# A change to a kernel

A Trainium2 kernel in raw Bass. Each change is traced through the code before it is run; then its result is given, and at the end why.

## The inputs

From the reference program:

~~~python
D_MODEL = 1024
BATCH = 1
SEQ = 256
DEPTH = 2
A_HEADS = 8
A_HEAD_DIM = 64
A_LATENT = 128
IDX_HEADS = 8
IDX_DIM = 32
TOPK_MAX = 256
Q_BLOCK = 128
R_HEADS = 4
R_DK = 128
R_DV = 128
R_CHUNK = 128
CONV_WIDTH = 31
P_HEADS = 8
P_NKEYS = 128
P_EXPERTS = P_NKEYS * P_NKEYS
P_QDIM = 256
P_TOPK = 16
P_TOKEN_BLOCK = 128
EPS = 1e-6
IN_SIZES = (A_HEADS * A_HEAD_DIM,
            A_LATENT,
            IDX_HEADS * IDX_DIM,
            IDX_DIM,
            IDX_HEADS,
            R_HEADS * R_DK,
            R_HEADS * R_DK,
            R_HEADS * R_DV,
            R_HEADS * R_DV)
W_IN_COLS = sum(IN_SIZES)
MIX_WIDTH = A_HEADS * A_HEAD_DIM + R_HEADS * R_DV
kernel_name = 'hybrid_dsa_retention_conformer_peer'
_drawn_inputs = setup_inputs
def setup_inputs(seed: int = 0) -> dict:
    key = jax.random.key(seed)
    ks = iter(jax.random.split(key, 32))
    n_even = (DEPTH + 1) // 2
    n_odd = DEPTH // 2
    D = D_MODEL
    def nrm(shape, scale):
        return jax.random.normal(next(ks), shape, jnp.float32) * scale
    def gain(shape):
        return 1.0 + nrm(shape, 0.01)
    return {
        'x': nrm((BATCH, SEQ, D), 1.0),
        'mix_norm_e': gain((n_even, D)),
        'w_in': nrm((n_even, D, W_IN_COLS), D ** -0.5),
        'kv_norm': gain((n_even, A_LATENT)),
        'w_uk': nrm((n_even, A_HEADS, A_LATENT, A_HEAD_DIM), A_HEAD_DIM ** -0.5),
        'w_uv': nrm((n_even, A_HEADS, A_LATENT, A_HEAD_DIM), A_LATENT ** -0.5),
        'w_o': nrm((n_even, MIX_WIDTH, D), MIX_WIDTH ** -0.5),
        'mix_norm_o': gain((n_odd, D)),
        'conv_w1': nrm((n_odd, D, 2 * D), D ** -0.5),
        'conv_b1': nrm((n_odd, 2 * D), 0.01),
        'conv_dw': nrm((n_odd, CONV_WIDTH, D), CONV_WIDTH ** -0.5),
        'conv_dw_b': nrm((n_odd, D), 0.01),
        'conv_ln_g': gain((n_odd, D)),
        'conv_ln_b': nrm((n_odd, D), 0.01),
        'conv_w2': nrm((n_odd, D, D), D ** -0.5),
        'conv_b2': nrm((n_odd, D), 0.01),
        'ffn_norm': gain((DEPTH, D)),
        'peer_wq': nrm((DEPTH, D, P_HEADS * P_QDIM), D ** -0.5),
        'peer_keys': nrm((DEPTH, 2, P_NKEYS, P_QDIM // 2), (P_QDIM // 2) ** -0.5),
        'peer_u': nrm((DEPTH, P_EXPERTS, D), D ** -0.5),
        'peer_v': nrm((DEPTH, P_EXPERTS, D), D ** -0.5),
        'final_norm': gain((D,)),
    }
def setup_inputs(seed=0):
    import zlib
    import numpy as np
    out = dict(_drawn_inputs(seed))
    spreads = {}
    factors = {'kv_norm': 8.0,
     'mix_norm_o': 8.0,
     'conv_b1': 8.0,
     'conv_dw_b': 5.412,
     'conv_ln_g': 8.0,
     'conv_ln_b': 8.0,
     'conv_b2': 7.175,
     'ffn_norm': 8.0,
     'peer_wq': 3.087,
     'peer_keys': 3.084,
     'peer_u': 3.387,
     'peer_v': 3.053,
     'final_norm': 5.512}
    for name, (base, spread) in spreads.items():
        noise = np.random.default_rng([zlib.crc32(name.encode()), seed]).standard_normal(out[name].shape)
        drawn = base * np.exp(spread * noise) if base else spread * noise
        out[name] = __import__('jax').numpy.asarray(drawn.astype(out[name].dtype))
    for name, factor in factors.items():
        out[name] = (out[name] * factor).astype(out[name].dtype)
    return out
~~~

## The kernel

This version passes the check below. Parts that the changes do not touch are left out, as marked.

~~~python
import concourse.bass as bass
from concourse import mybir
from contextlib import ExitStack
import numpy as np
P = 128
D = 1024
KD = D // P
TILES = 2
SEQ = TILES * P
LAYERS = 2
A_HEADS, A_DIM, LATENT = 8, 64, 128
I_HEADS, I_DIM = 8, 32
TOPK = SEQ // 4
R_HEADS, R_D = 4, 128
TAPS = 31
HIST = TAPS - 1
P_HEADS, P_TOP = 8, 16
PICKS = P_HEADS * P_TOP
# ... lines 19 to 27 left out
C_RG = C_RV + R_HEADS * R_D
C_END = C_RG + R_HEADS * R_D
W_PARTS = [(C_CKV, C_RQ), (C_QA, C_CKV), (C_RQ, C_RK), (C_RK, C_RV), (C_RV, C_RG), (C_RG, C_END)]
# ... lines 31 to 37 stand in the diff
TAKEN = -(2.0 ** 127)
OFF = -1e30
LOWEST = -3e38
# ... lines 41 to 50 left out
CP_DW, CP_BA, CP_BG, CP_DWB, CP_G, CP_B = 0, KD * TAPS, KD * TAPS + KD, KD * TAPS + 2 * KD, KD * TAPS + 3 * KD, KD * TAPS + 4 * KD
CP = CP_B + KD
def hybrid_decoder_trunk_kernel(nc, x, gains, w_in, kv_norm, uk_t, uv_w, w_o, rot, decay,
# ... lines 54 to 64 left out
    with ctx:
        def sb(name, shape, dt=f32):
            return ctx.enter_context(nc.sbuf_tensor(name, shape, dt))
        def sem(name):
            return ctx.enter_context(nc.semaphore(name))
        ring = sb("ring", [P, RING, 2 * D])
        x_tok = sb("x_tok", [P, TILES, D])
        h_tok = sb("h_tok", [P, TILES, D])
        h_t = sb("h_t", [P, KD, P])
        gain = sb("gain", [P, 2, D])
        wbuf = sb("wbuf", [P, WBUF, KD, WCOLS])
        conv_buf = sb("conv_buf", [P, KD * (HIST + P) + KD * P])
        glu = conv_buf[:, 0:KD * (HIST + P)].rearrange("p (k c) -> p k c", k=KD)
        y_t = conv_buf[:, KD * (HIST + P):].rearrange("p (k c) -> p k c", k=KD)
        z_t = h_t
        chan_sb = sb("chan_sb", [P, CP])
        gate_sig = sb("gate_sig", [P, 4, P])
        rstd_y = sb("rstd_y", [P, P])
        mean_w = sb("mean_w", [P, P])
        ident = sb("ident", [P, P])
        iota16 = sb("iota16", [P, P_TOP])
        eps = sb("eps", [P, 1])
        keys_sb = sb("keys_sb", [P, LAYERS, 2, P])
        q_t = sb("q_t", [P, 2, 2 * P])
        top_v = sb("top_v", [P, 2, 2, P_TOP])
        top_i = sb("top_i", [P, 2, 2, P_TOP], u32)
        rest = sb("rest", [P, 2, 2, P])
        best_v = sb("best_v", [P, 2, P_TOP])
        best_i = sb("best_i", [P, 2, P_TOP], u32)
        best_ab = sb("best_ab", [P, 2, 2, P_TOP], u32)
        onehot = sb("onehot", [P, 2, 2, P_TOP, P_TOP])
        e12 = sb("e12", [P, 2, 2, P_TOP])
        lead = sb("lead", [P, 2, P_TOP])
        expo = sb("expo", [P, 2, P_TOP])
        expo_sum = sb("expo_sum", [P, 2])
        gates = sb("gates", [P, TILES, PICKS])
        eidx = sb("eidx", [P, TILES, PICKS], u32)
        idx_now = sb("idx_now", [P, 2, RING], u32)
# ... lines 103 to 109 stand in the diff
        ring_flat = ring[:, :, :].rearrange("p r c -> p (r c)")
        at = [0]
        def in_ring(*dims):
# ... lines 113 to 118 left out
        w_part = [in_ring(KD, b - a) for a, b in W_PARTS]
# ... lines 120 to 127 left out
        assert at[0] <= KD * (C_RQ - C_CKV)
        decay_sb = [wbuf[:, 0, :, :].rearrange("p k c -> p (k c)")[:, 0:R_HEADS * P].rearrange("p (h c) -> p h c", h=R_HEADS)]
        at[0] = KD * (C_RQ - C_CKV)
        ql_t = [h_tok[:, 0, :], in_ring(A_HEADS * P)]
        logit.append(in_ring(A_HEADS * SEQ))
        assert at[0] <= KD * (C_RQ - C_CKV + C_CKV)
        part = KD * R_HEADS * R_D
        in_use = {(w_end - n * part) // (2 * D): job for n, job in ((4, ("rq", 1)), (2, ("rv", 1)), (1, ("rg", 1)), (0, None))}
# ... lines 136 to 151 left out
        score = in_ring(TILES, SEQ)
        decay_sb.append(ring_flat[:, dead_at:dead_at + R_HEADS * 2 * P].rearrange("p (h c) -> p h c", h=R_HEADS))
        assert at[0] <= RING * 2 * D, at[0]
# ... lines 155 to 161 stand in the diff
        ckv_raw = in_diag[:, 3 * SEQ:3 * SEQ + TILES * LATENT].rearrange("p (t c) -> p t c", t=TILES)
        mask = gate_sig[:, :, :].rearrange("p k c -> p (k c)").rearrange("p (t c) -> p t c", t=TILES)
        best8 = rstd_y[:, 0:8]
# ... lines 165 to 172 left out
        c_root = rstd_y[:, 114:116]
        c_rstd = rstd_y[:, 116:118]
        side = ctx.enter_context(nc.psum_tensor("side", [P, 4, 512], f32))
# ... lines 176 to 184 stand in the diff
        const_ready = sem("const_ready")
        gain_loaded = [sem(f"gain_loaded{i}") for i in range(2)]
        norm_root, h_ready, h_t_ps, h_t_ready = sem("norm_root"), sem("h_ready"), sem("h_t_ps"), sem("h_t_ready")
        x_ready = sem("x_ready")
        bias_added = sem("bias_added")
        proj_ps = sem("proj_ps")
        proj_read = [sem(f"proj_read{b}") for b in range(4)]
        ckv_root, c_ready = sem("ckv_root"), sem("c_ready")
        idx_ps, rel_ready, score_ready, causal_ready = sem("idx_ps"), sem("rel_ready"), sem("score_ready"), sem("causal_ready")
        taken_ready, mask_ready = sem("taken_ready"), sem("mask_ready")
        rot_ready = sem("rot_ready")
        ki_copied = sem("ki_copied")
        rg_sig = sem("rg_sig")
        ret_s_ps, ret_s_ready, ret_ps = sem("ret_s_ps"), sem("ret_s_ready"), sem("ret_ps")
        gn_var, gn_rooted, b_ready, b_t_ps, b_t_ready = sem("gn_var"), sem("gn_rooted"), sem("b_ready"), sem("b_t_ps"), sem("b_t_ready")
        ql_ps, ql_ready = sem("ql_ps"), sem("ql_ready")
        logit_ps, logit_ready, expo_ready, prob_ready = sem("logit_ps"), sem("logit_ready"), sem("attn_exp"), sem("prob_ready")
        p_t_ps, p_t_ready, o_ps, o_ready, a_ps, a_ready = (sem(n) for n in ("p_t_ps", "p_t_ready", "o_ps", "o_ready", "a_ps", "a_ready"))
        wo_ps = sem("wo_ps")
        w_loaded = [sem(f"w_loaded{i}") for i in range(WBUF)]
        q_ps, q_t_ready, s_ps, s_read, topk_on = sem("q_ps"), sem("q_t_ready"), sem("s_ps"), sem("s_read"), sem("topk_on")
# ... lines 206 to 212 stand in the diff
        w2_ps = sem("w2_ps")
        stored = sem("stored")
        block = ctx.enter_context(nc.Block())
        retention_ps = [side[:, 0:2, :], pm[:, 512:1536].rearrange("p (b c) -> p b c", b=2)]
        retained_ps = [side_flat[:, 1024:1536], pm[:, 1536:2048]]
        b_t_at = [side_flat[:, 0:512], pm[:, 0:512]]
        absorbed_ps = [side[:, 0:2, :], pm[:, 1024:2048].rearrange("p (b c) -> p b c", b=2)]
        logits_at = [side_flat[:, 0:A_HEADS * P], pm[:, 0:A_HEADS * SEQ]]
# ... lines 221 to 227 stand in the diff
            return (h % 2) * 2 + h // 2
        PROJ = [("ckv", 0, 0), ("ckv", 1, 0), ("qi", 0, 0), ("ki", 0, 0), ("qi", 1, 0), ("ki", 1, 0), ("qa", 0, 1), ("c_t", 0, 0),
# ... lines 230 to 234 left out
        def _(sp):
            for t in range(TILES):
                sp.dma_start(x_tok[:, t, :], x[t * P:(t + 1) * P, :]).then_inc(x_loaded[t], 16)
                if t == 0:
                    sp.dma_start(gain[:, 0, :], gains[0:1, :].broadcast_to([P, D])).then_inc(gain_loaded[0], 16)
# ... lines 240 to 249 left out
            def load_gain(kind, e):
# ... lines 251 to 256 left out
                sp.dma_start(gain[:, g % 2, :], row.broadcast_to([P, D])).then_inc(gain_loaded[g % 2], 16)
            def multiplied(n):
                if n < 4:
                    return wo_ps, n + 1
                if n < W_PHASE[1]:
                    kinds = (["q"] * 2 + ["q", "q", "o", "o"] * 2 + ["q"] * 2)[:n - 4 + 1]
                    return (q_ps, kinds.count("q")) if kinds[-1] == "q" else (wo_ps, 4 + kinds.count("o"))
# ... lines 264 to 266 left out
                for t, first in enumerate(W_CONV):
                    if first <= n < first + KD:
                        return pw_ps, t * KD + n - first + 1
                    if first + KD <= n < first + KD + 4:
                        return w2_ps, t * 4 + n - first - KD + 1
            def load_chunks(view, first, end, start=0):
                for c in range(start, end):
# ... lines 274 to 278 left out
                    sp.dma_start(wbuf[:, n % WBUF, :, :], view[:, :, c * WCOLS:(c + 1) * WCOLS]) \
# ... lines 280 to 294 left out
            load_chunks(w1_v, W_CONV[0], KD)
            load_gain("norm", 5)
            load_chunks(w2_v, W_CONV[0] + KD, 4)
# ... lines 298 to 301 left out
            load_chunks(w1_v, W_CONV[1], KD)
            load_gain("norm", 7)
            load_chunks(w2_v, W_CONV[1] + KD, 4)
# ... lines 305 to 312 left out
        def _(pool):
            pool.memset(ident[:, :], 1.0)
            pool.memset(mean_w[:, :], 1.0 / D)
            pool.memset(eps[:, :], EPS)
            pool.iota(iota16[:, :], [[1, P_TOP]], base=0, channel_multiplier=0,
                      allow_small_or_imprecise_dtypes=True).then_inc(const_ready, 1)
# ... lines 319 to 324 stand in the diff
                last = pool.tensor_copy(ki_w[:, k, :].rearrange("p (g c) -> p g c", g=4),
                                        w_part[0][:, k, c0:c0 + I_DIM].unsqueeze(1).broadcast_to([P, 4, I_DIM]))
# ... lines 327 to 333 left out
            def gathers(p):
                layer, t = p // 2, p % 2
                rounds = PICKS // RING
                with pool.Fori(0, rounds // 2) as i:
# ... lines 338 to 351 stand in the diff
                                    pool.wait_ge(proj_ps, job_of(*in_use[r]) + 1)
                                else:
                                    pool.wait_ge(b_t_ready, 2)
                            if r >= AHEAD:
                                pool.wait_ge(gathered[r - AHEAD], i * 32 + 16 * (r0 + 1))
                            elif p or half:
                                pool.wait_ge(gathered[r - AHEAD + RING], i * 32 + 16 * r0)
                            pool.sem_inc(may_gather, 1)
                            pool.indirect_dma_start(ring[:, r, :], None, table[layer],
                                                    bass.IndirectOffsetOnAxis(idx_now[:, half, r:r + 1], 0)) \
# ... lines 362 to 366 left out
        def _(act):
            def norm(e):
# ... lines 369 to 371 left out
                else:
                    act.wait_ge(x_ready, X_OF_NORM[e])
                act.activation(h_tok[:, t, :], x_tok[:, t, :], ACT.Square, accum_out=ss[:, e:e + 1])
                act.drain()
                act.activation(root[:, e:e + 1], ss[:, e:e + 1], ACT.Sqrt, bias=eps[:, :], scale=1.0 / D).then_inc(norm_root, 1)
            def keep_h_t(e, dst):
                act.wait_ge(h_t_ps, e + 1)
                act.copy(dst, norm_at(e).rearrange("p (k c) -> p k c", k=KD)).then_inc(h_t_ready, 1)
            act.wait_ge(const_ready, 2)
# ... lines 381 to 384 left out
            def read(kind, t):
                n = job_of(kind, t)
                act.wait_ge(proj_ps, n + 1)
                return pm[:, (n % 4) * 512:(n % 4) * 512 + 512], proj_read[n % 4]
            def columns(t):
                return slice(t * P, (t + 1) * P)
# ... lines 391 to 404 left out
            def relu_index(t):
                s = P * (t + 1)
                act.wait_ge(idx_ps, t + 1)
                act.activation(rel[t].rearrange("p (a c) -> p a c", a=4), side[:, :, 0:2 * s], ACT.Relu).then_inc(rel_ready, 1)
# ... lines 409 to 414 left out
            def gate_of_retention(t):
                n = job_of("rg", t)
                act.wait_ge(proj_ps, n + 1)
                act.activation(rg[:, t, :], pm[:, (n % 4) * 512:(n % 4) * 512 + 512], ACT.Sigmoid).then_inc(rg_sig, 1)
            def root_of_group_norm(t):
                g = slice(t * R_HEADS, (t + 1) * R_HEADS)
# ... lines 421 to 470 left out
            def expert_round(p, i, between=None):
                t = p % 2
                for b in range(RING // BATCH):
                    n0 = p * PICKS + b * BATCH
                    c = slice(b * BATCH, (b + 1) * BATCH)
                    act.wait_ge(dots_ready, i * RING + (n0 + BATCH))
                    act.activation(ge[:, c], hb[:, c], ACT.Gelu)
                    act.drain()
                    for j in range(BATCH):
                        r = b * BATCH + j
                        last = act.activation(act_v[:, r:r + 1], ge[:, r:r + 1], ACT.Copy,
                                              scale=gates[:, t, ds(i * RING + r, 1)])
                    last.then_inc(act_ready, BATCH)
                    act.drain()
# ... lines 485 to 491 stand in the diff
                act.drain()
            def gate_of_glu(t, n):
# ... lines 494 to 500 stand in the diff
                act.activation(z_t[:, :, :], y_t[:, :, :], ACT.Square).then_inc(ysq_ready, 1)
            def conv_root(t):
                act.wait_ge(var_ps, t + 1)
                act.activation(rstd_y[:, :], pm[:, P:2 * P], ACT.Sqrt, bias=eps[:, :]).then_inc(root_ready, 1)
            def conv_swish(t):
                act.wait_ge(u_ready, t + 1)
                act.activation(z_t[:, :, :], y_t[:, :, :], ACT.Sigmoid).then_inc(zsig_ready, 1)
            def conv_beside(t, i, b):
                if (i, b) in CONV_GATES:
                    gate_of_glu(t, CONV_GATES.index((i, b)))
                elif (i, b) == (3, 0):
# ... lines 512 to 517 stand in the diff
            keep_query(0, 0, 0)
            keep_probs(1)
            gate_exps(0, 0, (0,))
# ... lines 521 to 560 left out
        def _(dve):
            def norm(e):
# ... lines 563 to 565 left out
                dve.drain()
                g = GAIN_LOADS.index(("norm", SAME_GAIN.get(e, e)))
                dve.wait_ge(gain_loaded[g % 2], 16 * (g // 2 + 1))
                dve.scalar_tensor_tensor(out=h_tok[:, t, :], in0=x_tok[:, t, :], scalar=rstd[:, e:e + 1],
# ... lines 570 to 576 stand in the diff
            for t in range(TILES):
                dve.wait_ge(ckv_root, t + 1)
                dve.reciprocal(c_rstd[:, t:t + 1], c_root[:, t:t + 1])
                dve.drain()
                dve.scalar_tensor_tensor(out=c_tok[:, t, :], in0=ckv_raw[:, t, :], scalar=c_rstd[:, t:t + 1],
                                         in1=kvg, op0=ALU.mult, op1=ALU.mult).then_inc(c_ready, 1)
            def rotary(t, j):
# ... lines 584 to 586 left out
                ps = pm[:, (n % 4) * 512:(n % 4) * 512 + 512].rearrange("p (i a c) -> p i a c", i=2, a=2)
                tok = slice(t * P, (t + 1) * P)
                cos, sin = (rot_sb[:, w, tok].unsqueeze(1).broadcast_to([P, 2, P]) for w in range(2))
                for a in range(2):
                    dve.tensor_tensor(rot_cos[:, a, :, :], ps[:, :, a, :], cos, ALU.mult)
                    last = dve.tensor_tensor(rot_sin[:, a, :, :], ps[:, :, 1 - a, :], sin, ALU.mult)
# ... lines 593 to 595 left out
                dve.tensor_tensor(rqk[:, j, :, 1, tok], rot_cos[:, 1, :, :], rot_sin[:, 1, :, :], ALU.add).then_inc(rot_ready, 1)
                dve.drain()
            def swish_of_retention(t):
                n = job_of("rg", t)
                dve.wait_ge(rg_sig, t + 1)
                dve.tensor_tensor(rg[:, t, :], pm[:, (n % 4) * 512:(n % 4) * 512 + 512], rg[:, t, :], ALU.mult) \
                    .then_inc(proj_read[n % 4], 1)
            def index_scores(t):
# ... lines 604 to 606 left out
                dve.tensor_tensor(heads_rel, heads_rel, wi[:, t, :].unsqueeze(2).broadcast_to([P, I_HEADS, s]), ALU.mult)
                dve.drain()
                dve.tensor_reduce(score[:, t, 0:s], rel[t].rearrange("p (h s) -> p s h", h=I_HEADS), AX.X, ALU.add) \
                   .then_inc(score_ready, 1)
            def take_top(t):
# ... lines 612 to 618 left out
                dve.tensor_scalar(mask[:, t, 0:s], score[:, t, 0:s], TAKEN, OFF, ALU.not_equal, ALU.mult).then_inc(taken_ready, 1)
            def decay_scores(t):
# ... lines 621 to 623 left out
                dve.tensor_tensor(s_t[t].rearrange("p (b h) c -> p b h c", b=2),
                                  retention_ps[t][:, :, 0:2 * w].rearrange("p b (h c) -> p b h c", h=2),
                                  decay_sb[t].rearrange("p (b h) c -> p b h c", b=2), ALU.mult).then_inc(ret_s_ready, 1)
            def group_norm(t):
                ps = retained_ps[t]
                of_tile = slice(t * R_HEADS, (t + 1) * R_HEADS)
# ... lines 630 to 639 left out
                for h in range(R_HEADS):
                    g = t * R_HEADS + h
                    dve.tensor_scalar(b_tok[t][:, h * R_D:(h + 1) * R_D], ps[:, h * R_D:(h + 1) * R_D],
                                      gn_mv[:, g, 0:1], gn_rstd[:, g:g + 1], ALU.subtract, ALU.mult)
            def gate_retained(t):
                dve.drain()
                dve.tensor_tensor(b_tok[t], b_tok[t], rg[:, t, :], ALU.mult).then_inc(b_ready, 1)
            def logits(t):
# ... lines 648 to 651 left out
                dve.scalar_tensor_tensor(out=lg, in0=logits_at[t].rearrange("p (h s) -> p h s", h=A_HEADS),
                                         scalar=A_DIM ** -0.5, in1=mask[:, t, 0:s].unsqueeze(1).broadcast_to([P, A_HEADS, s]),
                                         op0=ALU.mult, op1=ALU.add)
# ... lines 655 to 658 left out
            def probs(t):
# ... lines 660 to 662 left out
                dve.tensor_reduce(row_sum, lg, AX.X, ALU.add)
                dve.drain()
                dve.reciprocal(row_inv, row_sum)
                dve.drain()
                dve.tensor_tensor(lg, lg, row_inv.unsqueeze(2).broadcast_to([P, A_HEADS, s]), ALU.mult).then_inc(prob_ready, 1)
                dve.drain()
            def add_projected(t, c):
                dve.wait_ge(wo_ps, 4 * t + c + 1)
                xs = x_tok[:, t, c * WCOLS:(c + 1) * WCOLS]
                dve.tensor_tensor(xs, xs, wo_at[t][c], ALU.add)
                if c == 3:
                    dve.drain().then_inc(x_ready, 1)
            index_scores(0)
            take_top(0)
            index_scores(1)
            rotary(0, 0)
# ... lines 679 to 686 left out
            add_projected(0, 0)
            add_projected(0, 1)
            logits(1)
            for c in range(2, 4):
                add_projected(0, c)
            def heads(p, i, pair=(0, 1)):
                t = p % 2
                both = [(b, j) for b in pair for j in range(2)]
                side = {(b, j): ps_s[:, b, j * P:(j + 1) * P] for b, j in both}
                flat = {b: cand[:, b, :, :].rearrange("p a b -> p (a b)") for b in pair}
                for b in pair:
                    dve.wait_ge(s_ps, i * 2 + (p * P_HEADS + b + 1))
                    dve.sem_inc(topk_on, 1)
                    for j in range(2):
                        dve.max(top_v[:, b, j, 0:8], side[b, j])
                dve.drain()
                for b, j in both:
                    dve.max_index(top_i[:, b, j, 0:8], top_v[:, b, j, 0:8], side[b, j])
                    last = dve.match_replace(rest[:, b, j, :], top_v[:, b, j, 0:8], side[b, j], LOWEST)
# ... lines 706 to 711 left out
                for b in pair:
                    dve.tensor_tensor(cand[:, b, :, :], top_v[:, b, 0, :].unsqueeze(2).broadcast_to([P, P_TOP, P_TOP]),
                                      top_v[:, b, 1, :].unsqueeze(1).broadcast_to([P, P_TOP, P_TOP]), ALU.add)
# ... lines 715 to 734 left out
                for b in pair:
                    dve.tensor_scalar(best_ab[:, b, 0, :], best_i[:, b, :], 4, None, ALU.logical_shift_right)
                    dve.tensor_scalar(best_ab[:, b, 1, :], best_i[:, b, :], P_TOP - 1, None, ALU.bitwise_and)
                dve.drain()
                for b in pair:
                    dve.tensor_tensor(onehot[:, b, :, :, :], best_ab[:, b, :, :].unsqueeze(3).broadcast_to([P, 2, P_TOP, P_TOP]),
                                      iota16[:, :].unsqueeze(1).unsqueeze(1).broadcast_to([P, 2, P_TOP, P_TOP]), ALU.is_equal)
                dve.drain()
                for b in pair:
                    dve.tensor_tensor(onehot[:, b, :, :, :], onehot[:, b, :, :, :],
                                      top_i[:, b, :, :].unsqueeze(2).broadcast_to([P, 2, P_TOP, P_TOP]), ALU.mult)
# ... lines 746 to 749 left out
                for b in pair:
                    dve.tensor_reduce(e12[:, b, :, :], onehot[:, b, :, :, :], AX.X, ALU.add)
                    dve.tensor_scalar(gates[:, t, ds(i * (2 * P_TOP) + b * P_TOP, P_TOP)], expo[:, b, :],
                                      expo_sum[:, b:b + 1], None, ALU.mult)
                dve.drain()
                for b in pair:
                    dve.scalar_tensor_tensor(out=eidx[:, t, ds(i * (2 * P_TOP) + b * P_TOP, P_TOP)], in0=e12[:, b, 0, :],
                                             scalar=float(P), in1=e12[:, b, 1, :], op0=ALU.mult, op1=ALU.add).then_inc(picks_ready, 1)
                dve.drain()
# ... lines 759 to 786 stand in the diff
                    dve.drain()
                else:
                    dve.wait_ge(small_loaded, 32)
                    dve.memset(glu[:, :, 0:HIST], 0.0)
            def conv_pair(t, q):
# ... lines 792 to 798 stand in the diff
                    for c in tiles:
                        src, dst = glu[:, c, w:w + P], y_t[:, c, :]
                        tap = chan_sb[:, CP_DW + c * TAPS + w:CP_DW + c * TAPS + w + 1]
                        if w == 0:
                            dve.wait_ge(glu_ready, 4 + t * KD + c + 1)
                            step = dve.tensor_scalar(dst, src, tap, chan_sb[:, CP_DWB + c:CP_DWB + c + 1], ALU.mult, ALU.add)
                        else:
                            dve.wait_ge(conv_steps, (4 * t + q) * 2 * TAPS + 2 * (w - 1) + c % 2 + 1)
                            step = dve.scalar_tensor_tensor(out=dst, in0=src, scalar=tap, in1=dst, op0=ALU.mult, op1=ALU.add)
                        step.then_inc(conv_steps, 1)
            def conv_centre(t):
                dve.wait_ge(mu_ps, t + 1)
                dve.tensor_tensor(y_t[:, :, :], y_t[:, :, :], pm[:, 0:P].unsqueeze(1).broadcast_to([P, KD, P]),
                                  ALU.subtract).then_inc(yc_ready, 1)
            def conv_norm(t):
# ... lines 814 to 816 left out
                dve.tensor_tensor(y_t[:, :, :], y_t[:, :, :], rstd_y[:, :].unsqueeze(1).broadcast_to([P, KD, P]), ALU.mult)
                dve.drain()
                for c in range(KD):
                    last = dve.tensor_scalar(y_t[:, c, :], y_t[:, c, :], chan_sb[:, CP_G + c:CP_G + c + 1],
                                             chan_sb[:, CP_B + c:CP_B + c + 1], ALU.mult, ALU.add)
                last.then_inc(u_ready, 1)
                dve.wait_ge(zsig_ready, t + 1)
                dve.tensor_tensor(z_t[:, :, :], z_t[:, :, :], y_t[:, :, :], ALU.mult).then_inc(z_ready, 1)
            def conv_out(t):
                g = GAIN_LOADS.index(("bias", t))
                dve.wait_ge(gain_loaded[g % 2], 16 * (g // 2 + 1))
                dve.tensor_tensor(x_tok[:, t, :], x_tok[:, t, :], gain[:, g % 2, :], ALU.add).then_inc(bias_added, 1)
                dve.drain()
                for c in range(4):
# ... lines 831 to 837 stand in the diff
            probs(1)
            rotary(1, 1)
# ... lines 840 to 843 left out
            group_norm(1)
            swish_of_retention(1)
            gate_retained(1)
            expert_round(0, 0)
            heads(0, 1)
            expert_round(0, 1)
            heads(0, 2)
            for c in range(4):
                add_projected(1, c)
            expert_round(0, 2)
            heads(0, 3)
            norm(3)
            with dve.Fori(0, 4) as i:
                expert_round(0, i + 3)
# ... lines 858 to 885 left out
        def _(pe):
            def norm_h_t(e):
                t = NORMS[e][1]
                pe.wait_ge(h_ready, e + 1)
                for k in range(KD):
                    last = pe.transpose(norm_at(e)[:, k * P:(k + 1) * P], h_tok[:, t, k * P:(k + 1) * P], ident[:, :])
                last.then_inc(h_t_ps, 1)
            def product(dst, lhs, rhs):
                for k in range(KD):
                    last = pe.matmul(dst, lhs(k), rhs(k), start=(k == 0), stop=(k == KD - 1))
                return last
            pe.sem_inc(v_multiplied, RING)
            pe.wait_ge(const_ready, 2)
# ... lines 899 to 901 left out
            def project(kind, t, before_last=None):
# ... lines 903 to 907 left out
                ps, w, h = pm[:, (n % 4) * 512:(n % 4) * 512 + 512], w_part[part], h_in[t]
                if kind == "ckv":
                    product(ps[:, 0:LATENT], lambda k: h[:, k, :], lambda k: w[:, k, 0:LATENT])
                    c0 = C_WI - C_CKV
                    last = product(ps[:, LATENT:LATENT + I_HEADS], lambda k: h[:, k, :], lambda k: w[:, k, c0:c0 + I_HEADS])
                elif kind == "qi":
                    c0 = C_QI - C_CKV
                    for i in range(2):
                        last = product(ps[:, i * P:(i + 1) * P], lambda k: w[:, k, c0 + i * P:c0 + (i + 1) * P], lambda k: h[:, k, :])
                elif kind == "ki":
                    pe.wait_ge(ki_copied, 1)
                    last = product(ps[:, 0:P], lambda k: ki_w[:, k, :], lambda k: h[:, k, :])
                elif kind == "qa":
                    for i in range(4):
                        last = product(ps[:, i * P:(i + 1) * P], lambda k: w[:, k, i * P:(i + 1) * P], lambda k: h[:, k, :])
                elif kind in ("rq", "rk"):
                    for i in range(2):
                        for a in range(2):
# ... lines 926 to 928 left out
                            last = product(ps[:, (2 * i + a) * P:(2 * i + a + 1) * P], lambda k: w[:, k, c0:c0 + 2 * R_D - 1:2],
                                           lambda k: h[:, k, :])
                else:
                    last = product(ps[:, :], lambda k: h[:, k, :], lambda k: w[:, k, :])
                last.then_inc(proj_ps, 1)
            def transpose_latents():
# ... lines 935 to 937 left out
                for t in range(TILES):
                    last = pe.transpose(pm[:, (n % 4) * 512 + t * P:(n % 4) * 512 + (t + 1) * P], c_tok[:, t, :], ident[:, :])
                last.then_inc(proj_ps, 1)
            def index_products(t):
# ... lines 942 to 946 left out
                for h in range(I_HEADS):
                    rows = slice((h % 4) * I_DIM, (h % 4 + 1) * I_DIM)
                    c0 = (h // 4) * s
                    last = pe.matmul(side[:, h % 4, c0:c0 + s], qi_t[rows, h // 4, t * P:(t + 1) * P], ki_t[rows, 0:s], start=True, stop=True)
                last.then_inc(idx_ps, 1)
            def retention_scores(t):
                pe.wait_ge(rot_ready, 2 * (t + 1))
                for b in range(2):
                    for h in (b, b + 2):
                        rows = slice(b * 64, b * 64 + 64)
                        for n, s in enumerate((t, 0)[:t + 1]):
                            c0 = (h // 2) * P * (t + 1) + n * P
                            for a in range(2):
                                last = pe.matmul(retention_ps[t][:, b, c0:c0 + P],
                                                 rqk[rows, 1, h // 2, a, s * P:(s + 1) * P], rqk[rows, 0, h // 2, a, t * P:(t + 1) * P],
                                                 start=(a == 0), stop=(a == 1))
                last.then_inc(ret_s_ps, 1)
            def retain(t):
# ... lines 965 to 967 left out
                for h in range(R_HEADS):
                    dst = retained_ps[t][:, h * R_D:(h + 1) * R_D]
                    v = slice(h * R_D, (h + 1) * R_D)
                    last = pe.matmul(dst, s_t[t][:, head_slot(h), 0:P], rv[:, t, v], start=True, stop=(t == 0))
                    if t:
                        last = pe.matmul(dst, s_t[t][:, head_slot(h), P:2 * P], rv[:, 0, v], start=False, stop=True)
                last.then_inc(ret_ps, 1)
            def transpose_retained(t):
                pe.wait_ge(b_ready, t + 1)
                for h in range(R_HEADS):
                    last = pe.transpose(b_t_at[t][:, h * P:(h + 1) * P], b_tok[t][:, h * R_D:(h + 1) * R_D], ident[:, :])
                last.then_inc(b_t_ps, 1)
            def absorb(t):
# ... lines 981 to 988 left out
                for h in range(A_HEADS):
                    rows = slice((h % 2) * A_DIM, (h % 2 + 1) * A_DIM)
                    last = pe.matmul(absorbed_ps[t][:, h % 2, (h // 2) * P:(h // 2 + 1) * P], ukt_sb[rows, h // 2, :],
                                     qa_t[rows, h // 2, t * P:(t + 1) * P], start=True, stop=True)
# ... lines 993 to 1005 left out
            def transpose_probs(t):
# ... lines 1007 to 1010 left out
                for k in range(t + 1):
                    for h in range(A_HEADS):
                        c0 = (k * A_HEADS + h) * P
                        last = pe.transpose(p_t_at[t][:, c0:c0 + P], logit[t][:, h * s + k * P:h * s + (k + 1) * P], ident[:, :])
                last.then_inc(p_t_ps, 1)
            def latent_sums(t):
                pe.wait_ge(p_t_ready, t + 1)
                for half in range(2):
                    for k in range(t + 1):
                        last = pe.matmul(o_at[t][:, half * 512:(half + 1) * 512], c_tok[:, k, :], p_t[t][:, k, half * 512:(half + 1) * 512],
# ... lines 1021 to 1028 left out
            def chunk(n):
                pe.wait_ge(w_loaded[n % WBUF], 16 * (n // WBUF + 1))
                return wbuf[:, n % WBUF, :, :]
            def output_product(t, c):
                pe.wait_ge(a_ready, t + 1)
                pe.wait_ge(b_t_ready, t + 1)
                w = chunk(W_O[t] + c + (t and c // 2 * 2))
                product(wo_at[t][c], lambda k: mix_t[t][:, k, :], lambda k: w[:, k, :]).then_inc(wo_ps, 1)
            for kind, t in (("ckv", 0), ("ckv", 1), ("qi", 0), ("ki", 0), ("qi", 1), ("ki", 1)):
                project(kind, t)
            index_products(0)
            project("qa", 0)
# ... lines 1041 to 1070 left out
            def queries(p, i, b):
# ... lines 1072 to 1076 left out
                for j in range(2):
                    last = product(ps_q[:, b, j * P:(j + 1) * P], lambda k: wbuf[:, b, k, j * P:(j + 1) * P], lambda k: h_t[:, k, :])
# ... lines 1079 to 1087 left out
                    queries(p, i, n)
                else:
                    scores(p, i, n - 2)
# ... lines 1091 to 1111 stand in the diff
                pe.wait_ge(conv_steps, (t + 1) * KD * TAPS)
                product(pm[:, 0:P], lambda k: mean_w[:, :], lambda k: y_t[:, k, :]).then_inc(mu_ps, 1)
            def conv_variance(t):
                pe.wait_ge(ysq_ready, t + 1)
                product(pm[:, P:2 * P], lambda k: mean_w[:, :], lambda k: z_t[:, k, :]).then_inc(var_ps, 1)
# ... lines 1117 to 1123 stand in the diff
                    conv_in(t, CONV_INS.index((i, b)))
                elif (i, b) == (2, 2):
                    conv_mean(t)
# ... lines 1127 to 1185 left out
def kernel(**inputs):
# ... lines 1187 to 1191 left out
    taps = a["conv_dw"][0].T.reshape(KD, P, TAPS).transpose(1, 0, 2).reshape(P, KD * TAPS)
    arrays = {
# ... lines 1194 to 1202 left out
        "w1": a["conv_w1"][0].reshape(D, 2, KD, P).transpose(0, 2, 1, 3).reshape(D, 2 * D),
# ... lines 1204 to 1219 left out
~~~

## The check

Each version is built for the chip and then run in the instruction-level simulator with its race detector on. The run must end, and the outputs must be finite and agree with the reference within bounds. A version can fail by a data race, a semaphore race, a deadlock, NaN or inf, wrong values, a read of memory that it has not written, or a refusal by the build. The simulator fills memory that was never written with NaN and refuses most reads of bytes that still belong to an earlier tile. The race detector takes semaphore waits and drains, with what follows from them, as order. Queue order serves between TensorE's matmuls and transposes, except in the row-tile case below; on another engine it does not order a compute instruction's write after an earlier compute instruction's read, whatever the distance. It also counts as data races, when nothing orders them, two engines on one PSUM bank and 32-partition quadrant, reads included; two matmuls from different row tiles of one tiling mode into one bank and quadrant; and two Pool instructions in which different Q7 cores both read or both write the same 16 partitions, the cores being counted from each operand's start partition. A wait on an engine's compute instruction covers its earlier compute instructions. Most reads of SBUF or PSUM bytes last written under another tensor's name are refused, padding included.

## Change 1, to the kernel above

~~~diff
--- before.py
+++ after.py
@@ -31,7 +31,8 @@
 RING = 16
 AHEAD = 5
 BATCH = 4
-HALF = D // 2
+HALF = P // 2
+COLS = D // 2
 WCOLS = 256
 WBUF = 2
 MASKED = -(2.0 ** 126)
@@ -103,7 +104,10 @@
         hb = sb("hb", [P, RING])
         ge = sb("ge", [P, RING])
         act_v = sb("act_v", [P, RING])
-        diag = sb("diag", [P, 2 * BATCH, P])
+        diag_all = sb("diag_all", [P, 8 * P])
+        diag = diag_all[:, 0:2 * BATCH * HALF].rearrange("p (k c) -> p k c", k=2 * BATCH)
+        cand = diag_all[:, 4 * P:8 * P].rearrange("p (h a b) -> p h a b", h=2, a=P_TOP)
+        ident2 = sb("ident2", [P, HALF])
         ss = sb("ss", [P, len(NORMS)])
         root = sb("root", [P, len(NORMS)])
         rstd = sb("rstd", [P, len(NORMS)])
@@ -155,7 +159,7 @@
         h_in = [conv_buf[:, t * D:(t + 1) * D].rearrange("p (k c) -> p k c", k=KD) for t in range(TILES)]
         mix_t = [h_in[0], h_in[0]]
         ki_w = h_t
-        in_diag = diag[:, :, :].rearrange("p k c -> p (k c)")
+        in_diag = diag_all[:, :]
         rot_cos = onehot[:, 0, :, :, :].rearrange("p a b c -> p (a b c)").rearrange("p (a i c) -> p a i c", a=2, i=2)
         rot_sin = in_diag[:, 0:2 * SEQ].rearrange("p (a i c) -> p a i c", a=2, i=2)
         kvg = in_diag[:, 2 * SEQ:2 * SEQ + LATENT]
@@ -176,9 +180,8 @@
         side_flat = side[:, :, :].rearrange("p b c -> p (b c)")
         ps_s = side[:, 0:2, :]
         ps_q = side[:, 0:2, 2 * P:4 * P]
-        acc = side[:, 2, :]
-        cand = side[:, 3, :].rearrange("p (h a b) -> p h a b", h=2, a=P_TOP)
         pm = ctx.enter_context(nc.psum_tensor("pm", [P, 4 * 512], f32))
+        acc = [[side[:, 2, :], side[:, 3, :]], [pm[:, 1024:1536], pm[:, 1536:2048]]]
         x_loaded = [sem(f"x_loaded{t}") for t in range(TILES)]
         w_in_loaded = [sem(f"w_in_loaded{i}") for i in range(len(W_PARTS))]
         rot_loaded, uk_loaded, small_loaded, decay_loaded = sem("rot_loaded"), sem("uk_loaded"), sem("small_loaded"), sem("decay_loaded")
@@ -206,7 +209,7 @@
         lead_ready, gate_exp, picks_ready = sem("lead_ready"), sem("gate_exp"), sem("picks_ready")
         gathered = [sem(f"gathered{r}") for r in range(RING)]
         idx_copied, may_gather = sem("idx_copied"), sem("may_gather")
-        dots_ready, act_ready, diag_ready, v_added, v_multiplied = (sem(n) for n in ("dots_ready", "act_ready", "diag_ready", "v_added", "v_multiplied"))
+        dots_ready, act_ready, diag_ready, v_multiplied = (sem(n) for n in ("dots_ready", "act_ready", "diag_ready", "v_multiplied"))
         pw_ps, sig_ready, glu_ready = sem("pw_ps"), sem("sig_ready"), sem("glu_ready")
         conv_steps, mu_ps, yc_ready, ysq_ready, var_ps, root_ready, u_ready, zsig_ready, z_ready = (
             sem(n) for n in ("conv_steps", "mu_ps", "yc_ready", "ysq_ready", "var_ps", "root_ready", "u_ready", "zsig_ready", "z_ready"))
@@ -221,7 +224,7 @@
         p_t_at = [side_flat[:, 1024:2048], pm[:, :]]
         o_at = [side_flat[:, 0:1024], pm[:, 512:1536]]
         a_at = [side_flat[:, 1536:2048], pm[:, 1536:2048]]
-        wo_at = [[side_flat[:, c * 512:c * 512 + WCOLS] for c in range(4)], [pm[:, c * 512:c * 512 + WCOLS] for c in range(4)]]
+        wo_at = [[side_flat[:, c * 512:c * 512 + WCOLS] for c in range(4)], [pm[:, c * WCOLS:(c + 1) * WCOLS] for c in range(4)]]
         def norm_at(e):
             return side_flat[:, 1024:2048] if e == 2 else pm[:, 1024:2048] if e == 1 else pm[:, 0:1024]
         def head_slot(h):
@@ -319,6 +322,8 @@
             pool.wait_ge(const_ready, 1)
             pool.affine_select(out=ident[:, :], in_=ident[:, :], compare_op=ALU.is_equal, fill=0.0, base=0,
                                pattern=[[-1, P]], channel_multiplier=1).then_inc(const_ready, 1)
+            pool.wait_ge(const_ready, 2)
+            pool.tensor_tensor(ident2[:, :], ident[:, 0:HALF], ident[:, HALF:P], ALU.add).then_inc(const_ready, 1)
             c0 = C_KI - C_CKV
             pool.wait_ge(w_in_loaded[0], 16)
             for k in range(KD):
@@ -338,14 +343,13 @@
                     for half in range(2):
                         r0 = p * rounds + half
                         pool.wait_ge(picks_ready, i * 2 + (r0 + 1))
-                        pool.wait_ge(v_added, i * (2 * RING) + (r0 * RING + 1))
+                        pool.wait_ge(v_multiplied, i * (2 * RING) + (r0 * RING + 1))
                         pool.sem_inc(may_gather, 1)
                         pool.tensor_copy(idx_now[:, half, :], eidx[:, t, ds(i * (2 * RING) + half * RING, RING)]) \
                             .then_inc(idx_copied, 1)
                         pool.wait_ge(idx_copied, i * 2 + (r0 + 1))
                         for r in range(RING):
                             freed = r0 * RING + r + 1
-                            pool.wait_ge(v_added, i * (2 * RING) + freed)
                             pool.wait_ge(v_multiplied, i * (2 * RING) + freed)
                             if p == 0 and half == 0 and r in in_use:
                                 if in_use[r]:
@@ -485,7 +489,7 @@
                     act.wait_ge(v_multiplied, i * RING + (RING + n0 - BATCH))
                     for j in range(BATCH):
                         r = b * BATCH + j
-                        act.activation(diag[:, (b % 2) * BATCH + j, :], ident[:, :], ACT.Copy,
+                        act.activation(diag[:, (b % 2) * BATCH + j, :], ident2[:, :], ACT.Copy,
                                        scale=act_v[:, r:r + 1]).then_inc(diag_ready, 1)
                     if between:
                         between(b)
@@ -494,7 +498,7 @@
                 c = n % 4
                 act.wait_ge(pw_ps, t * KD + n + 1)
                 act.wait_ge(glu_ready, t * KD + n + 1)
-                act.activation(gate_sig[:, c, :], pm[:, c * 512 + P:c * 512 + 2 * P], ACT.Sigmoid,
+                act.activation(gate_sig[:, c, :], pm[:, c * WCOLS + P:c * WCOLS + 2 * P], ACT.Sigmoid,
                                bias=chan_sb[:, CP_BG + n:CP_BG + n + 1]).then_inc(sig_ready, 1)
             def conv_square(t):
                 act.wait_ge(yc_ready, t + 1)
@@ -512,6 +516,7 @@
                     conv_root(t)
                 elif (i, b) == (3, 1):
                     conv_swish(t)
+            act.wait_ge(const_ready, 3)
             norm(2)
             exp_logits(1)
             keep_input(2)
@@ -570,7 +575,6 @@
                                          in1=gain[:, g % 2, :], op0=ALU.mult, op1=ALU.mult).then_inc(h_ready, 1)
             dve.sem_inc(s_read, 2)
             dve.sem_inc(glu_ready, 4)
-            dve.sem_inc(v_added, RING)
             norm(0)
             norm(1)
             dve.wait_ge(uk_loaded, 48)
@@ -759,28 +763,26 @@
             def expert_round(p, i, between=None):
                 t = p % 2
                 rounds = PICKS // RING
-                xs = x_tok[:, t, 0:HALF]
-                def dot(r):
+                for r in range(RING):
+                    if between:
+                        between(r)
                     dve.wait_ge(gathered[r], i * 16 + 16 * (p * rounds + 1))
                     dve.scalar_tensor_tensor(out=ring[:, r, 0:D], in0=ring[:, r, 0:D], scalar=1.0, in1=h_tok[:, t, :],
                                              op0=ALU.mult, op1=ALU.mult, accum_out=hb[:, r:r + 1]).then_inc(dots_ready, 1)
-                def add_v(r):
-                    n = p * PICKS + r
-                    if r % BATCH == 0:
-                        dve.wait_ge(act_ready, i * RING + (n + BATCH))
-                    dve.wait_ge(v_added, i * RING + (n + RING))
-                    dve.scalar_tensor_tensor(out=xs, in0=ring[:, r, D:D + HALF], scalar=act_v[:, r:r + 1], in1=xs,
-                                             op0=ALU.mult, op1=ALU.add).then_inc(v_added, 1)
-                for r in range(RING + BATCH):
-                    if between:
-                        between(r)
-                    if r < RING:
-                        dot(r)
-                    if r >= BATCH:
-                        add_v(r - BATCH)
             def close_sum(p):
+                t = p % 2
                 dve.wait_ge(v_multiplied, RING + (p + 1) * PICKS)
-                dve.tensor_copy(x_tok[:, p % 2, HALF:D], acc).then_inc(x_ready, 1)
+                for i in range(2):
+                    rows = slice(i * HALF, (i + 1) * HALF)
+                    for c in range(2):
+                        dve.tensor_copy(x_tok[rows, t, c * COLS:(c + 1) * COLS], acc[i][c][rows, :])
+                dve.drain()
+                for i in range(2):
+                    rows, others = slice(i * HALF, (i + 1) * HALF), slice((1 - i) * HALF, (2 - i) * HALF)
+                    for c in range(2):
+                        xs = x_tok[rows, t, c * COLS:(c + 1) * COLS]
+                        last = dve.tensor_tensor(xs, xs, acc[i][c][others, :], ALU.add)
+                last.then_inc(x_ready, 1)
             def glu_history(t):
                 if t:
                     dve.tensor_copy(glu[:, :, 0:HIST], glu[:, :, P:P + HIST])
@@ -792,7 +794,7 @@
                 tiles = range(2 * q, 2 * q + 2)
                 for c in tiles:
                     dve.wait_ge(sig_ready, t * KD + c + 1)
-                    dve.scalar_tensor_tensor(out=glu[:, c, HIST:HIST + P], in0=pm[:, (c % 4) * 512:(c % 4) * 512 + P],
+                    dve.scalar_tensor_tensor(out=glu[:, c, HIST:HIST + P], in0=pm[:, (c % 4) * WCOLS:(c % 4) * WCOLS + P],
                                              scalar=chan_sb[:, CP_BA + c:CP_BA + c + 1], in1=gate_sig[:, c % 4, :],
                                              op0=ALU.add, op1=ALU.mult).then_inc(glu_ready, 1)
                 for w in range(TAPS):
@@ -831,7 +833,7 @@
                     n = 4 * t + c
                     dve.wait_ge(w2_ps, n + 1)
                     xs = x_tok[:, t, c * WCOLS:(c + 1) * WCOLS]
-                    dve.tensor_tensor(xs, xs, pm[:, c * 512:c * 512 + WCOLS], ALU.add)
+                    dve.tensor_tensor(xs, xs, pm[:, c * WCOLS:(c + 1) * WCOLS], ALU.add)
                 dve.drain().then_inc(x_ready, 1)
             dve.wait_ge(const_ready, 2)
             norm(2)
@@ -1091,21 +1093,34 @@
             def open_sum(p):
                 if p:
                     pe.wait_ge(x_ready, (0, 3, 5, 7)[p])
-                pe.matmul(acc, ident[:, :], x_tok[:, p % 2, HALF:D], start=True, stop=False)
+                for c in range(2):
+                    for j in range(2):
+                        for i in range(2):
+                            rows = slice(i * HALF, (i + 1) * HALF)
+                            out_rows = slice(j * HALF, (j + 1) * HALF)
+                            pe.matmul(acc[i][c][out_rows, :], ident[rows, out_rows], x_tok[rows, p % 2, c * COLS:(c + 1) * COLS],
+                                      start=True, stop=False)
             def expert_round(p, i, between=None, last=False):
-                for r in range(RING):
-                    n = p * PICKS + r
-                    pe.wait_ge(diag_ready, i * RING + (n + 1))
-                    pe.matmul(acc, diag[:, r % (2 * BATCH), :], ring[:, r, D + HALF:2 * D],
-                              start=False, stop=(last and r == RING - 1)) \
-                        .then_inc(v_multiplied, 1)
-                    if between and (r + 1) % BATCH == 0:
-                        between(r // BATCH)
+                for r0 in range(0, RING, 2):
+                    n = p * PICKS + r0
+                    pe.wait_ge(diag_ready, i * RING + (n + 2))
+                    for c in range(2):
+                        for r in (r0, r0 + 1):
+                            for half in range(2):
+                                rows = slice(half * HALF, (half + 1) * HALF)
+                                j = (half + r) % 2
+                                step = pe.matmul(acc[half][c][j * HALF:(j + 1) * HALF, :], diag[rows, r % (2 * BATCH), :],
+                                                 ring[rows, r, D + c * COLS:D + (c + 1) * COLS],
+                                                 start=False, stop=(last and r >= RING - 2))
+                            if c:
+                                step.then_inc(v_multiplied, 1)
+                    if between and (r0 + 2) % BATCH == 0:
+                        between(r0 // BATCH)
             def conv_in(t, c):
                 w = chunk(W_CONV[t] + c)
                 pe.wait_ge(glu_ready, t * KD + c + 1)
                 for j in range(2):
-                    last = product(pm[:, (c % 4) * 512 + j * P:(c % 4) * 512 + (j + 1) * P],
+                    last = product(pm[:, (c % 4) * WCOLS + j * P:(c % 4) * WCOLS + (j + 1) * P],
                                    lambda k: w[:, k, j * P:(j + 1) * P], lambda k: h_t[:, k, :])
                 last.then_inc(pw_ps, 1)
             def conv_mean(t):
@@ -1117,7 +1132,7 @@
             def conv_out(t, c):
                 pe.wait_ge(z_ready, t + 1)
                 w = chunk(W_CONV[t] + KD + c)
-                dst = pm[:, c * 512:c * 512 + WCOLS]
+                dst = pm[:, c * WCOLS:(c + 1) * WCOLS]
                 product(dst, lambda k: z_t[:, k, :], lambda k: w[:, k, :]).then_inc(w2_ps, 1)
             def conv_beside(t, i, b):
                 if (i, b) in CONV_INS:
~~~

### Trace

1. Hunks in order.
- Constants: `HALF` goes from 512 to 64, and `COLS` is 512.
- SBUF: `diag_all` [128, 1024], `diag` in columns 0:512, `cand` in 512:1024, and a new `ident2`. `in_diag` is retargeted to `diag_all`.
- PSUM: `acc` becomes four banks, side 2 and 3 and pm 2 and 3.
- `v_added` is removed from the declaration, Pool's waits and DVE's seed.
- `wo_at[1]` moves from pm banks 0..3 at pitch 512 to columns 0:1024 at pitch 256.
- Pool builds `ident2`; ACT makes 64-wide diags after `const_ready` 3.
- The conv gate, pair, in and out use pitch 256 in pm.
- DVE `expert_round` drops `add_v`, and its `between` calls go from 20 to 16. `close_sum` is rewritten.
- PE `open_sum` and `expert_round` use 64x64 tiles.

2. Is the algebra right? `ident2[p, c]` is 1 where c = p mod 64. The diag of rows `half` is then a 64x64 diagonal, and its matmul adds act times v for tokens of `half` into partitions `j*64..` of `acc[half][c]`. Over r, j alternates. `open_sum` puts x in `acc[i][c]` partitions j = i and zeros in j != i. `close_sum` copies `acc[i][c][rows, :]` and adds `acc[i][c][others, :]`. Values agree.

3. Row tiles: half 0 writes only `acc[0]` (side 2, 3) and half 1 only `acc[1]` (pm 2, 3). No two row tiles share a bank. `start=True` clears the bank in the two quadrants of j only, so the other j keeps its bits. Both j are opened before any accumulation.

4. Count of `v_multiplied`: each pair increments once per r in the c = 1 pass, so 16 a round. For r0 = 0, the first increment stands on the c = 1, half 1 matmul of r = 0, after both c = 0 matmuls of r = 0. For r = 15 it is the last matmul. The seed is 16, and Pool's wait for slot r of round 1 is 16 + r + 1, so slot r has been read. ACT's wait of 16 + n0 - 4 frees the diags of batch b - 2. PE's `n + 2` fits inside a batch of 4, so there is no deadlock.

5. What did `v_added` protect? DVE's read of v and of `act_v` is gone with it. Reuse of `hb[:, r]` is ordered through `gathered`, then `v_multiplied`, `diag_ready` and ACT's Gelu. `act_v` and `ge` are reused behind ACT drains. This removal holds.

6. `ident2`: Pool waits for `const_ready` 2, its own affine_select, and all operands start at partition 0. ACT waits for 3. Increments are chained, so waits for 2 stay unambiguous.

7. `cand` in SBUF covers the old `kvg` and `ckv_raw` columns 512:1024. Their DVE reads precede drains inside `rotary`. `rot_sin` is 0:512 and disjoint. Lines 165 to 172 may place more there and are left out. `diag` covers `rot_sin`, but ACT writes it only after `dots_ready`, behind `rotary(1, 1)` on DVE.

8. `close_sum` operands: one SBUF and one PSUM input start in different quadrants. The Vector engine page limits only two SBUF inputs and the PSUM page allows one PSUM tensor, so this is legal. The drain separates copy from add. The next `open_sum` waits on `x_ready`, whose increment is on the last add.

9. pm banks 2 and 3 are now held during p = 0. `a_at[1]` and `retained_ps[1]` lie in bank 3. Where PE calls `open_sum(0)` is left out, so this stays open.

10. The pitch change: does sharing a bank add a collision? The PSUM page says two engines on one bank and quadrant collide, reads against reads included, whatever the columns. Formerly conv c = 0..3 had banks 0, 1, 2, 3. Now c = 0, 1 are in bank 0 and c = 2, 3 in bank 1.

11. Run `conv_pair(0, 0)`. For c = 0, DVE runs `dve.wait_ge(sig_ready, t * KD + c + 1)`, which is 1, and reads pm[0:128]. ACT's `gate_of_glu(0, 1)` waits for `pw_ps` 2 and `glu_ready` 2, the latter met by the seed of 4, and reads pm[384:512], also bank 0. Neither named wait orders the two reads. The same holds for every even c, for example c = 6 with `sig_ready` 7 against gate 7 in bank 1.

12. PE against readers: `conv_in(0, 1)` waits for `glu_ready` 2, already met, and writes pm[256:512] in bank 0, while gate 0 may read pm[128:256] after `pw_ps` 1. `conv_in(0, 4)` waits for `glu_ready` 5, which covers c = 0 only; DVE's read of c = 1 at pm[256:384] is the same bank. These thresholds fit four separate banks and were not altered.

13. Could the expert chain order them? ACT's diag of a later batch follows its earlier gates, and PE waits for that diag, so a same-slot schedule would order gate n before `conv_in(n + 1)`. Within that chain DVE sees ACT's progress only through `gathered`, about a round late. So step 11 needs gate 2q+1 about a round ahead of its pair, although `conv_mean` already stands at (2, 2). `CONV_INS`, `CONV_GATES` and DVE's slots are left out, so certainty is not available.

14. `conv_out`: DVE waits for `w2_ps` n + 1 and reads pm[0:256], while PE's `conv_out(t, 1)` waits only for `z_ready` and its weights and writes pm[256:512], bank 0. `add_projected(1, 2)` waits for `wo_ps` 7 and reads bank 1; `output_product(1, 3)` writes bank 1 with no wait on that read. For c = 0 and 1 the chunk order q, q, o, o puts both products ahead of the queries of `heads(0, 2)`, whose `s_ps` DVE awaits. For c = 2 and 3 that depends on left-out lines.

15. The lost `between(16..19)` calls would matter if a conv step hung on them; the caller is left out.

16. Weighing: the tiling, sums and semaphore counts hold. The weak place is the packing of two conv or projection outputs per bank with waits that still guard by slot. Several pairs have no direct wait, and only an unseen slot schedule could save them all. The likely first failure is a PSUM bank conflict, met in the tile 1 projection or the convolution. Wrong values from a missing `between` step rank behind it.

Verdict before the run: it fails with a data race (chance of passing: 35 in 100).

### Result

The version failed with a data race.

~~~text
PsumBankConflict: PSUM bank conflict (core 0): DVE READ(pm) and the earlier PE WRITE(pm) both use PSUM bank 5, partitions 0-31, and nothing orders them: the earlier instruction is PE instruction #776 and engine DVE is only synchronized with PE instructions through #768.
Prior Instruction I-6643 :  PE Matmult out=[dt.float32@pm_set+768:[[2048, 128], [1, 256]]] in=[dt.float32@wbuf_set+3840:[[4096, 128], [1, 256]], dt.float32@conv_buf_set+896:[[2288, 128], [1, 128]]] start_tensor_calc=False stop_tensor_calc=True tile_size=(128, 128) tile_position=(0, 0)  update:S[wo_ps]++1
Current Instruction I-3515 : DVE TensorTensor wait:S[wo_ps]>=7 out=[dt.float32@x_tok_set+1536:[[2048, 128], [1, 256]]] in=[dt.float32@x_tok_set+1536:[[2048, 128], [1, 256]], dt.float32@pm_set+512:[[2048, 128], [1, 256]]] op=AluOpType.add 
~~~

## Why change 1 failed

Another version passed the same check. Against the failing version (the hunks that bear on the fault; 7 others are left out):

~~~diff
--- before.py
+++ after.py
@@ -203,13 +203,13 @@
         ql_ps, ql_ready = sem("ql_ps"), sem("ql_ready")
         logit_ps, logit_ready, expo_ready, prob_ready = sem("logit_ps"), sem("logit_ready"), sem("attn_exp"), sem("prob_ready")
         p_t_ps, p_t_ready, o_ps, o_ready, a_ps, a_ready = (sem(n) for n in ("p_t_ps", "p_t_ready", "o_ps", "o_ready", "a_ps", "a_ready"))
-        wo_ps = sem("wo_ps")
+        wo_ps, projected_added = sem("wo_ps"), sem("projected_added")
         w_loaded = [sem(f"w_loaded{i}") for i in range(WBUF)]
         q_ps, q_t_ready, s_ps, s_read, topk_on = sem("q_ps"), sem("q_t_ready"), sem("s_ps"), sem("s_read"), sem("topk_on")
         lead_ready, gate_exp, picks_ready = sem("lead_ready"), sem("gate_exp"), sem("picks_ready")
         gathered = [sem(f"gathered{r}") for r in range(RING)]
         idx_copied, may_gather = sem("idx_copied"), sem("may_gather")
-        dots_ready, act_ready, diag_ready, v_multiplied = (sem(n) for n in ("dots_ready", "act_ready", "diag_ready", "v_multiplied"))
+        dots_ready, act_ready, diag_ready, pair_on, v_multiplied = (sem(n) for n in ("dots_ready", "act_ready", "diag_ready", "pair_on", "v_multiplied"))
         pw_ps, sig_ready, glu_ready = sem("pw_ps"), sem("sig_ready"), sem("glu_ready")
         conv_steps, mu_ps, yc_ready, ysq_ready, var_ps, root_ready, u_ready, zsig_ready, z_ready = (
             sem(n) for n in ("conv_steps", "mu_ps", "yc_ready", "ysq_ready", "var_ps", "root_ready", "u_ready", "zsig_ready", "z_ready"))
@@ -224,7 +224,7 @@
         p_t_at = [side_flat[:, 1024:2048], pm[:, :]]
         o_at = [side_flat[:, 0:1024], pm[:, 512:1536]]
         a_at = [side_flat[:, 1536:2048], pm[:, 1536:2048]]
-        wo_at = [[side_flat[:, c * 512:c * 512 + WCOLS] for c in range(4)], [pm[:, c * WCOLS:(c + 1) * WCOLS] for c in range(4)]]
+        wo_at = [[side_flat[:, c * 512:c * 512 + WCOLS] for c in range(4)], [pm[:, c % 2 * 512:c % 2 * 512 + WCOLS] for c in range(4)]]
         def norm_at(e):
             return side_flat[:, 1024:2048] if e == 2 else pm[:, 1024:2048] if e == 1 else pm[:, 0:1024]
         def head_slot(h):
@@ -673,7 +673,7 @@
             def add_projected(t, c):
                 dve.wait_ge(wo_ps, 4 * t + c + 1)
                 xs = x_tok[:, t, c * WCOLS:(c + 1) * WCOLS]
-                dve.tensor_tensor(xs, xs, wo_at[t][c], ALU.add)
+                dve.tensor_tensor(xs, xs, wo_at[t][c], ALU.add).then_inc(projected_added, 1)
                 if c == 3:
                     dve.drain().then_inc(x_ready, 1)
             index_scores(0)
@@ -848,9 +847,11 @@
             gate_retained(1)
             expert_round(0, 0)
             heads(0, 1)
+            for c in range(2):
+                add_projected(1, c)
             expert_round(0, 1)
             heads(0, 2)
-            for c in range(4):
+            for c in range(2, 4):
                 add_projected(1, c)
             expert_round(0, 2)
             heads(0, 3)
@@ -1034,6 +1035,8 @@
             def output_product(t, c):
                 pe.wait_ge(a_ready, t + 1)
                 pe.wait_ge(b_t_ready, t + 1)
+                if t and c >= 2:
+                    pe.wait_ge(projected_added, 4 + c - 1)
                 w = chunk(W_O[t] + c + (t and c // 2 * 2))
                 product(wo_at[t][c], lambda k: mix_t[t][:, k, :], lambda k: w[:, k, :]).then_inc(wo_ps, 1)
             for kind, t in (("ckv", 0), ("ckv", 1), ("qi", 0), ("ki", 0), ("qi", 1), ("ki", 1)):
~~~

`wo_at[1]` was packed to `pm[:, c * WCOLS:(c + 1) * WCOLS]`, so outputs c = 2 (pm 512:768) and c = 3 (pm 768:1024) share one 512-column bank, the message's bank 5. DVE's `add_projected(1, 2)` waits for `wo_ps` 4·1 + 2 + 1 = 7. That is PE's product c = 2, and the message puts DVE's knowledge of PE at #768. PE goes on to the eight matmuls of c = 3, ending in #776, which writes pm+768 and raises `wo_ps` to 8. Neither wait in `output_product`, nor the wait for weights in `chunk`, concerns DVE's reads, so read I-3515 and write I-6643 are unordered.

The repair alternates banks with `c % 2 * 512`, so neighbouring outputs lie apart. A bank is then reused two outputs later, guarded by `pe.wait_ge(projected_added, 4 + c - 1)`: 5 for c = 2 (tile 0's four adds plus one) and 6 for c = 3. DVE's first two adds move ahead of `expert_round(0, 1)` and `heads(0, 2)`, so that PE's new wait is likely not held behind DVE work that itself needs PE. This cures the fault.

The deciding rule is in the task's check and the PSUM page: two engines may not touch one bank and 32-partition quadrant together, disjoint columns included. By that page a chip that overlaps them raises `PSUM_COLLISION` and readers mostly get wrong data, so it would be harmed too (not run). The passing kernel gave each c its own bank.

The trace in hindsight. The forecast was right. Step 14 decided it: it named `add_projected(1, 2)` waiting for `wo_ps` 7 against `output_product(1, 3)` in bank 1 of pm, exactly the reported pair. Its numbers recount, as do those of steps 4, 11 and 12. 

Step 14 left c = 2 and 3 to unseen lines. The printed chunk order q, q, o, o already puts those products after the queries of `heads(0, 2)`, though PE's calls are left out. Steps 9, 13 and 15 also rested on left-out lines. The printed hunks of the repair leave the 64x64 tiling, `ident2` and the 16 `between` calls alone; if the 7 left-out hunks do too, its pass settles steps 3, 6, 9 and 15 for the simulator. The convolution's shared banks, the second suspicion of steps 11, 12 and 14, are neither named by the message nor touched by the printed hunks; whether they would have been reported is not shown.

To carry over. When PSUM outputs are packed closer together, recount each one by bank and quadrant, and for every reader look for a wait that holds the producer's next write to that same bank, not just to the same columns.
